# A change to a kernel

A Trainium2 kernel in Tile. Each change is traced through the code before it is run; then its result is given, and at the end why.

## The inputs

From the reference program:

~~~python
D_MODEL = 1024
BATCH = 1
SEQ = 512
DEPTH = 1
GDN_HEADS = 8
GDN_HEAD_DIM = 128
GDN_WIDTH = GDN_HEADS * GDN_HEAD_DIM
SSD_HEADS = 16
SSD_HEAD_DIM = 64
SSD_WIDTH = SSD_HEADS * SSD_HEAD_DIM
SSD_GROUPS = 2
SSD_STATE = 128
BC_WIDTH = SSD_GROUPS * SSD_STATE
MIX_WIDTH = GDN_WIDTH + SSD_WIDTH
CONV_K = 7
CHUNK = 64
N_EXPERTS = 16
EXPERT_FF = 512
EC_FACTOR = 2
EPS = 1e-6
DT_MIN = 1e-3
DT_MAX = 0.1
CONV_CH = 3 * GDN_WIDTH + SSD_WIDTH + 2 * BC_WIDTH
GATE_CH = GDN_WIDTH + SSD_WIDTH
SCALAR_CH = 4 * GDN_HEADS + 2 * SSD_HEADS
PROJ_OUT = CONV_CH + GATE_CH + SCALAR_CH
F32 = jnp.float32
DEPTH_2 = 2
N_META = 16
HEAD_DIM = 64
N_Q_HEADS = 8
N_KV_HEADS = 2
GROUP = N_Q_HEADS // N_KV_HEADS
ATTN_WIDTH = N_Q_HEADS * HEAD_DIM
KV_WIDTH = N_KV_HEADS * HEAD_DIM
WINDOW = 128
BLOCK = 128
CONV_CH_2 = D_MODEL // 2
CONV_WIDTH = 31
N_BUCKETS = 32
MAX_DISTANCE = 128
D_FF = 2816
N_EXPERTS_2 = 8
TOP_K = 2
D_EXPERT = 1408
N_DENSE = (DEPTH_2 + 1) // 2
N_MOE = DEPTH_2 // 2
def setup_inputs(seed=0):
    out = dict(first_inputs(seed))
    for name, value in second_inputs(seed + 1).items():
        if name != "x":
            out[name + "_2"] = value
    return out
def setup_inputs(seed=0):
    import zlib
    import numpy as np
    out = dict(_drawn_inputs(seed))
    spreads = {}
    factors = {'conv_b': 3.436,
     'gdn_norm_w': 4.659,
     'ssd_D': 6.439,
     'ssd_norm_w': 3.305,
     'norm2_w': 3.162,
     'conv_b_2': 7.308,
     'conv_ln_g_2': 8.0,
     'conv_ln_b_2': 8.0,
     'sinks_2': 21.462,
     'rel_bias_2': 3.278}
    for name, (base, spread) in spreads.items():
        noise = np.random.default_rng([zlib.crc32(name.encode()), seed]).standard_normal(out[name].shape)
        drawn = base * np.exp(spread * noise) if base else spread * noise
        out[name] = __import__('jax').numpy.asarray(drawn.astype(out[name].dtype))
    for name, factor in factors.items():
        out[name] = (out[name] * factor).astype(out[name].dtype)
    return out
~~~

## The kernel

This version passes the check below. Parts that the changes do not touch are left out, as marked.

~~~python
import math
from contextlib import ExitStack
import numpy as np
import concourse.bass as bass
import concourse.tile as tile
from concourse import mybir
F32 = mybir.dt.float32
F32R = mybir.dt.float32r
BF16 = mybir.dt.bfloat16
I32 = mybir.dt.int32
U32 = mybir.dt.uint32
AF = mybir.ActivationFunctionType
# ... lines 13 to 15 left out
P = 128
D = 1024
T = 512
NT = 4
KD = 8
# ... lines 21 to 23 left out
LN_EPS = 1e-5
# ... lines 25 to 81 left out
def rsqrt(k, v, n, p=P, col=False):
    nc = k.nc
    y = k.tiny.tile([P, n], F32, name="rs_y")
    q = k.tiny.tile([P, n], F32, name="rs_q")
    t = k.tiny.tile([P, n], I32, name="rs_t")
    nc.vector.tensor_scalar(t[:p], v.bitcast(I32), 1, None, op0=ALU.logical_shift_right)
    nc.vector.tensor_scalar(y[:p].bitcast(I32), t[:p], -1.0, float(0x5F3759DF), op0=ALU.mult, op1=ALU.add)
    if col:
        z = k.tiny.tile([P, n], F32, name="rs_z")
        nc.vector.tensor_scalar_mul(z[:p], v, -0.5)
    for _ in range(3):
        if col:
            nc.vector.scalar_tensor_tensor(q[:p], y[:p], y[:p], z[:p], op0=ALU.mult, op1=ALU.mult)
        else:
            nc.vector.tensor_tensor(q[:p], y[:p], y[:p], op=ALU.mult)
            nc.vector.scalar_tensor_tensor(q[:p], q[:p], -0.5, v, op0=ALU.mult, op1=ALU.mult)
        nc.vector.scalar_tensor_tensor(y[:p], q[:p], 1.5, y[:p], op0=ALU.add, op1=ALU.mult)
    return y[:p]
def split_w(k, raw, kc, w, tag="w"):
# ... lines 101 to 103 left out
    nc.scalar.activation(hi, raw, AF.Copy)
    (nc.gpsimd if k.lo_pool else nc.vector).tensor_tensor(lo, raw, hi.bitcast(F32), op=ALU.subtract)
    return hi, lo
def load_w(k, src):
    kc, w = src.shape[1:]
    raw = k.wp.tile([P, kc, w], F32, name="wraw", tag="wraw", bufs=3)
    k.nc.sync.dma_start(raw, src)
    return split_w(k, raw, kc, w)
def mm3(nc, out, wh, wl, ah, al, kc, ws=slice(None), ts=slice(None), first=True, last=True):
    n = 3 * kc
    j = 0
    for kk in range(kc):
        for w, a in ((wh, ah), (wh, al), (wl, ah)):
# ... lines 117 to 128 left out
def norm1(k, pool, ps):
# ... lines 130 to 134 left out
    with k.tc.tile_pool(name="n1", bufs=4) as tp:
        for c in range(NT):
            xt = tp.tile([P, D], F32, name="xt")
            nc.sync.dma_start(xt, k.i["x"][c * P:(c + 1) * P, :])
            sq = tp.tile([P, D], F32, name="sq", bufs=2)
# ... lines 140 to 142 left out
            nc.vector.tensor_scalar(v, ss, 1.0 / D, EPS, op0=ALU.mult, op1=ALU.add)
            r = rsqrt(k, v, 1)
            nt = tp.tile([P, D], F32, name="nt")
# ... lines 146 to 157 left out
    tag, bufs = k.mm[k.mmi]
    return ps.tile(shape, F32, name=name, tag=tag, bufs=bufs)
def proj_chunk(k, ps, nh, nl, src):
    w = src.shape[2]
    wh, wl = load_w(k, src)
    po = prod_bank(k, ps, [P, T], "po")
    mm3(k.nc, po[:w], wh, wl, nh, nl, KD)
    return po[:w]
def conv_silu(k, pool, po, ch, name, bufs=2, tag=None):
# ... lines 167 to 181 left out
def scal_stage(k, pool, tmp, ps, nh, nl):
# ... lines 183 to 217 left out
    nb = slice(0, 16)
    nc.vector.tensor_scalar(az[:, :, nb], z[:, :, nb], 0.0, None, op0=ALU.is_ge)
    nc.vector.tensor_tensor(az[:, :, nb], az[:, :, nb], e[:, :, nb], op=ALU.max)
    nc.vector.tensor_scalar_add(a[:, :, nb], e[:, :, nb], 1.0)
    nc.vector.reciprocal(a[:, :, nb], a[:, :, nb])
    nc.vector.tensor_tensor(xc, dtc, row(nA), op=ALU.mult)
    nc.vector.tensor_tensor(xc[:, :, nb], az[:, :, nb], a[:, :, nb], op=ALU.mult)
# ... lines 225 to 261 left out
def decay(k, pool, ps, d, r, bufs, want_eg=False, gb=4):
# ... lines 263 to 277 left out
def gdn_front(k, pool, ps, nh, nl, h, out):
# ... lines 279 to 298 left out
    rk = rsqrt(k, sk, NT)
# ... lines 300 to 346 left out
def gdn_pair(k, pool, ps, h0, fr, fill, store):
# ... lines 348 to 456 left out
        be = k.tiny.tile([P, NT], F32, name="be")
# ... lines 458 to 484 left out
        at = {(hi, di): step if di == 0 else NT - 1 - step for hi, di in sys}
# ... lines 486 to 517 left out
    for hi in range(2):
# ... lines 519 to 525 left out
        ro = rsqrt(k, vv, NT)
        on = pool.tile([P, NT, P], F32, name="on", tag="eg", bufs=2)
        nc.vector.tensor_tensor(on, op, bcol(ro, P), op=ALU.mult)
# ... lines 529 to 578 left out
def ssd_gate(k, pool, ps, nh, nl, g, out):
    nc = k.nc
    for half in range(2):
        ws = []
        for kh in range(2):
            raw = k.wp.tile([P, 2, 4, P], F32, name="zraw", tag="wraw", bufs=3)
            nc.sync.dma_start(raw, k.i["w_z"][g, half, kh])
            ws.append(split_w(k, raw.rearrange("p a k f -> p (a k) f"), KD, P))
# ... lines 587 to 602 left out
def ssd_group(k, pool, ps, g, fr, zs, fill, store):
# ... lines 604 to 611 left out
    for f in range(4):
        y = t4(f"y{f}")
        Db = k.D[:, g * 8 + 2 * f:g * 8 + 2 * f + 2]
# ... lines 615 to 629 left out
        py = ps.tile([P, NT, P], F32, name="py", tag="o", bufs=2)
# ... lines 631 to 685 left out
    r = rsqrt(k, vv, NT)
# ... lines 687 to 695 left out
def out_part(k, wk, ps, h, c0, n, hi, lo):
    nc = k.nc
    for f in range(KD):
        wh, wl = load_w(k, k.i["w_out"][f, c0 // 8][:, c0 % 8:c0 % 8 + n])
        po = prod_bank(k, ps, [P, T], "po2")
        j = 0
        for kk in range(n):
            for w, a in ((wh, hi), (wh, lo), (wl, hi)):
# ... lines 704 to 716 left out
    def tile(self, shape, dtype, name, tag=None, bufs=1):
        tag = tag or name
        return (self.b if tag in self.tags else self.a).tile(shape, dtype, name=name, tag=tag, bufs=bufs)
# ... lines 720 to 737 left out
def mixer(k, mixd, nx, open_h):
    nc, tc = k.nc, k.tc
    k.mm, k.mmi = BANKS, 0
    with ExitStack() as st:
# ... lines 742 to 751 left out
        k.D = row_load(k, big, k.i["ssd_D"], "Drow")
        nh, nl = norm1(k, big, ps)
        with tc.tile_pool(name="tp", bufs=1) as tp:
# ... lines 755 to 758 left out
        pool = Split(st.enter_context(tc.tile_pool(name="gdn", bufs=1)),
                     st.enter_context(tc.tile_pool(name="gdn2", bufs=1)),
# ... lines 761 to 768 left out
        with tc.tile_pool(name="gdnb", bufs=1) as k.pb:
# ... lines 770 to 793 left out
        wk = st.enter_context(tc.tile_pool(name="ssx", bufs=1))
# ... lines 795 to 824 left out
        def weights():
            for kk in range(4):
                raw = k.wp.tile([P, 2, 512], F32, name="wraw", tag="wraw", bufs=3)
                nc.sync.dma_start(raw, k.i["w_out_end"][kk])
                for q in range(2):
# ... lines 830 to 832 left out
                    nc.scalar.activation(hi, raw[:, q], AF.Copy)
                    nc.gpsimd.tensor_tensor(lo, raw[:, q], hi.bitcast(F32), op=ALU.subtract)
# ... lines 835 to 871 left out
        for c in range(NT):
            for q in range(2):
                po = ps.tile([P, T], F32, name="po3", tag="g", bufs=4)
                j = 0
                for kk in range(4):
                    wh, wl = wt[kk, q]
                    for a, w in ((hi, wh), (lo, wh), (hi, wl)):
# ... lines 879 to 882 left out
            junk = k.wp.tile([P, D], F32, name="junkr", tag="wlo")
# ... lines 884 to 886 left out
            nc.vector.tensor_scalar(vr, ss, 1.0 / D, EPS, op0=ALU.mult, op1=ALU.add)
            r = rsqrt(k, vr, 1)
# ... lines 889 to 908 left out
        self.slots = [p for p, n in pools for _ in range(n)]
        self.i = 0
    def tile(self):
        p = self.slots[self.i % len(self.slots)]
        self.i += 1
        return p.tile([P, 2048], F32, name="we", bufs=self.slots.count(p))
# ... lines 915 to 924 left out
def expert_choice(k, h1, nx, lg, pool_a, n_a, hm):
# ... lines 926 to 928 left out
    with ExitStack() as st:
# ... lines 930 to 938 left out
        with ExitStack() as s2:
            rp = s2.enter_context(tc.tile_pool(name="ecr", bufs=1))
            wk = s2.enter_context(tc.tile_pool(name="ecrw", bufs=2))
# ... lines 942 to 944 left out
            aff = rp.tile([P, NT, NE], F32, name="aff")
# ... lines 946 to 954 left out
            work = rp.tile([NE, T], F32, name="work")
            nc.vector.tensor_copy(work, pa)
            top = rp.tile([NE, 2, CAP], F32, name="top")
            ti = rp.tile([NE, CAP], U32, name="topi")
# ... lines 959 to 965 left out
            pair = rp.tile([NE, 8], F32, name="pair")
            nc.vector.tensor_reduce(pair, id_[:NE, :NE].rearrange("p (r e) -> p r e", e=2), axis=AX.X, op=ALU.add)
            odd = rp.tile([NE, 2], F32, name="odd")
            nc.vector.tensor_reduce(odd, id_[:NE, :NE].rearrange("p (r e) -> p e r", e=2), axis=AX.X, op=ALU.add)
            spread = rp.tile([NE, 2, 2, CAP], F32, name="spread")
# ... lines 971 to 978 left out
        with ExitStack() as s2:
            yp = s2.enter_context(tc.tile_pool(name="ecy", bufs=1))
            wk = s2.enter_context(tc.tile_pool(name="ecyw", bufs=2))
            ps = s2.enter_context(tc.tile_pool(name="ps4", bufs=1, space=PSUM))
            def gather(r):
                xg = wk.tile([P, D], F32, name="exg", bufs=2)
# ... lines 985 to 989 left out
            for r in range(8):
# ... lines 991 to 1000 left out
                oh = wk.tile([P, T], F32R, name="eoh", bufs=3)
                nc.vector.tensor_scalar(oh, iot, si[:, r:r + 1], None, op0=ALU.is_equal)
# ... lines 1003 to 1034 left out
                ohs.append(oh)
# ... lines 1036 to 1062 left out
def row_stats(k, src, mv):
# ... lines 1064 to 1068 left out
    nc.vector.bn_aggr(mv, stt[:p, :n, :].rearrange("p a b -> p (a b)"))
def norm_scale(k, mv, eps):
    nc = k.nc
    p, c = mv.shape[:2]
    v = k.tiny.tile([P, c], F32, name="nsv")
    nc.vector.tensor_scalar_add(v[:p], mv[:, :, 1], eps)
    r = rsqrt(k, v[:p], c, p)
    m = k.tiny.tile([P, c], F32, name="nsm")
    nc.vector.scalar_tensor_tensor(m[:p], mv[:, :, 0], -1.0, r, op0=ALU.mult, op1=ALU.mult)
    return r, m[:p]
def layer_norm_rows(k, wk, src, dst, g, b, eps, p=P):
# ... lines 1080 to 1084 left out
    mv = k.tiny.tile([P, 2], F32, name="bmv")
    nc.vector.bn_aggr(mv[:p], stt[:p, :n // 512, :].rearrange("p a b -> p (a b)"))
    v = k.tiny.tile([P, 1], F32, name="bv1")
    nc.vector.tensor_scalar_add(v[:p], mv[:p, 1:2], eps)
    r = rsqrt(k, v[:p], 1, p)
    if g is None:
        nc.vector.tensor_scalar(dst, src, mv[:p, 0:1], r, op0=ALU.subtract, op1=ALU.mult)
        return
    t = wk.tile([P, n], F32, name="lnt", bufs=2)
    nc.vector.tensor_scalar(t[:p], src, mv[:p, 0:1], r, op0=ALU.subtract, op1=ALU.mult)
    nc.gpsimd.tensor_tensor(t[:p], t[:p], g[:p], op=ALU.mult)
    nc.vector.tensor_tensor(dst, t[:p], b[:p], op=ALU.add)
class Between:
    def __init__(self, k, pool, n, h1):
        self.k, self.h1 = k, h1
        a, b = (pool.tile([P, 2048], F32, name="we", bufs=n) for _ in range(2))
        self.rows = a[:, :D], a[:, D:], b[:, :D]
        self.junk = b[:, D:]
        for t, n in zip(self.rows, ("final_norm_w", "emb_ln_g_2", "emb_ln_b_2")):
            src = k.i[n]
            k.nc.sync.dma_start(t, bass.AP(tensor=src.tensor, offset=src.offset, ap=[[0, P], [1, D]]))
# ... lines 1106 to 1112 left out
    def chunk(self, c, src):
# ... lines 1114 to 1119 left out
        mv = k.tiny.tile([P, 2], F32, name="bmv")
        row_stats(k, x, mv)
        v = k.tiny.tile([P, 1], F32, name="bv")
        nc.vector.tensor_scalar(v, ss, LN_EPS / D, LN_EPS * EPS, op0=ALU.mult, op1=ALU.add)
        nc.vector.tensor_tensor(v, v, mv[:, 1:2], op=ALU.add)
        s = rsqrt(k, v, 1, P, True)
        nc.vector.scalar_tensor_tensor(x, x, mv[:, 0:1], g, op0=ALU.subtract, op1=ALU.mult)
# ... lines 1127 to 1150 left out
def expand_bias(k, tp, ps, tag, bufs):
# ... lines 1152 to 1155 left out
    oh = tp.tile([33, 640], F32, name="bkt")
    nc.scalar.dma_start(oh, k.i["buckets"])
    ext = tp.tile([NH2, 640], F32, name="ext")
    for c in range(2):
        pe = ps.tile([NH2, 320], F32, name="pe", tag=tag, bufs=bufs)
        nc.tensor.matmul(pe, rel, oh[:, c * 320:(c + 1) * 320], start=True, stop=True)
# ... lines 1162 to 1180 left out
def ln_rows(k, x, g, b, st, pool_add=False):
    nc = k.nc
    p = x.shape[0]
    mv = k.tiny.tile([P, 2], F32, name="lmv")
    nc.vector.bn_aggr(mv[:p], st.rearrange("p a b -> p (a b)"))
    v = k.tiny.tile([P, 1], F32, name="lnv")
    nc.vector.tensor_scalar_add(v[:p], mv[:p, 1:2], LN_EPS)
    r = rsqrt(k, v[:p], 1, p, True)
    nc.vector.scalar_tensor_tensor(x, x, mv[:p, 0:1], g[:p], op0=ALU.subtract, op1=ALU.mult)
# ... lines 1190 to 1205 left out
class RowsOut:
    def __init__(self, k, ps, wo, src, kn, bufs):
        self.k, self.ps, self.wo, self.src, self.kn, self.bufs = k, ps, wo, src, kn, bufs
        self.wt = {}
    def load(self, q, am=None):
        for _ in self.steps(q, am):
            pass
    def steps(self, q, am=None):
# ... lines 1214 to 1217 left out
        for k0 in range(0, kn, 4):
            raws = []
            for ka in range(k0, min(k0 + 4, kn), 2):
                w = min(2, kn - ka)
                raw = k.wp.tile([P, 2, 512], F32, name="wraw", tag="wraw", bufs=3)
                nc.sync.dma_start(raw[:, :w], self.src[ka:ka + w, :, q * 512:(q + 1) * 512].rearrange("k p c -> p k c"))
                for a in range(w):
                    hi = self.wo.tile([P, 512], F32R, name="woh", bufs=self.bufs)
                    lo = self.wo.tile([P, 512], F32R, name="wol", bufs=self.bufs)
                    nc.scalar.activation(hi, raw[:, a], AF.Copy)
                    nc.vector.tensor_tensor(lo, raw[:, a], hi.bitcast(F32), op=ALU.subtract)
                    wt.append((hi, lo))
                    raws.append(raw[:, a])
                yield
            if am is not None:
                for i, raw in enumerate(raws):
                    self.meta_mm(am, k0 + i, raw, k0 == 0, k0 + i + 4 >= kn)
# ... lines 1235 to 1238 left out
    def run(self, ah, al, h, scale, m0=0, am=None, hm=None, wk=None, done=None):
        k, nc, kn, ps = self.k, self.k.nc, self.kn, self.ps
        sts = k.tiny.tile([P, NT + 1, 2, 6], F32, name="rst", bufs=1)
        for q in range(2):
            qs = slice(q * 512, (q + 1) * 512)
            if q not in self.wt:
                self.load(q, am)
            elif am is not None:
                self.pm = ps.tile([P, 512], F32, name="pmeta", tag="t", bufs=2)
                for kk in range(kn):
                    for j in range(2):
                        self.meta_mm(am, kk, self.wt[q][kk][j].bitcast(F32), kk < 4 and j == 0, kk + 4 >= kn and j == 1)
            if am is not None:
                ms = wk.tile([P, 512], F32, name="msum", bufs=1)
                nc.scalar.activation(ms, self.pm, AF.Copy)
                pr = ps.tile([NM, 512], F32, name="pmr", tag="t", bufs=2)
                nc.tensor.matmul(pr, k.c["sel32"], ms, start=True, stop=True)
                nc.vector.scalar_tensor_tensor(hm[:, qs], hm[:, qs], scale, pr, op0=ALU.mult, op1=ALU.add)
                if done:
                    nc.vector.bn_stats(sts[:NM, NT, q, :], hm[:, qs])
                if q and done:
                    done(NT, sts[:NM, NT])
            for c in range(NT):
                po = ps.tile([P, 512], F32, name="pro", tag="d", bufs=2)
                sl = slice(m0 + c * P, m0 + (c + 1) * P)
                j = 0
                for kk in range(kn):
                    wh, wl = self.wt[q][kk]
                    for a, w in ((ah, wh), (al, wh), (ah, wl)):
                        nc.tensor.matmul(po, a[kk][:, sl], w, start=j == 0, stop=j == 3 * kn - 1)
                        j += 1
                hc = h[:, c, qs]
                nc.vector.scalar_tensor_tensor(hc, hc, scale, po, op0=ALU.mult, op1=ALU.add)
                if done:
                    nc.vector.bn_stats(sts[:, c, q, :], hc)
                if q and done:
                    done(c, sts[:, c])
def seg(ap, n):
    return ap.rearrange("p (a b) -> p a b", a=2) if n == L else ap.rearrange("p (a b) -> p a b", a=1)
def lin(k, ps, blocks, ah, al, n, tag="mm", bufs=3, base=0):
# ... lines 1279 to 1283 left out
    nb = len(blocks)
    for bi, (wh, wl) in enumerate(blocks):
        kn = wh.shape[1]
        for a in range(na):
            c0 = base + a * w
            mm3(nc, po[:, a, :w], wh, wl, ah[:, kc:kc + kn], al[:, kc:kc + kn], kn, ts=slice(c0, c0 + w),
                first=bi == 0, last=bi == nb - 1)
# ... lines 1291 to 1294 left out
        self.k, self.wk, self.ps, self.qT, self.kT, self.vt, self.vm, self.oT = k, wk, ps, qT, kT, vt, vm, oT
# ... lines 1296 to 1336 left out
        k, nc, ps, wk = self.k, self.k.nc, self.ps, self.wk
# ... lines 1338 to 1371 left out
        of = os_.rearrange("p h d -> p (h d)")
# ... lines 1373 to 1375 left out
        k, nc, ps, wk, qT, kT, snk = self.k, self.k.nc, self.ps, self.wk, self.qT, self.kT, self.snk
# ... lines 1377 to 1410 left out
        of = os_.rearrange("p h d -> p (h d)")
# ... lines 1412 to 1415 left out
def mix_layer(k, h, hm, hh, hl, layer, finish):
# ... lines 1417 to 1423 left out
    with ExitStack() as st:
# ... lines 1425 to 1432 left out
        slot = lambda nm, shape, tag: ma.tile(shape, F32, name=nm, tag=tag)
# ... lines 1434 to 1485 left out
        at = Attention(k, mb, ps, layer, qT, kT, vt, vm, oT, n, score)
# ... lines 1487 to 1494 left out
        def conv_norm():
            ch = ma.tile([P, 4, n], F32R, name="ch", tag="s0")
            for c0, w in [(m0 + c * P, P) for c in range(NT)] + ([(0, NM)] if m0 else []):
# ... lines 1498 to 1501 left out
                layer_norm_rows(k, mb, pt[:w].rearrange("p f i -> p (f i)"), cn[:w], None, None, LN_EPS, w)
# ... lines 1503 to 1538 left out
        oh = ma.tile([P, 4, n], F32R, name="oh", tag="s1")
        ol = ma.tile([P, 4, n], F32R, name="ol", tag="s2")
        for f in range(4):
            nc.scalar.activation(oh[:, f, :], oT[:, f, :], AF.Copy)
            nc.vector.tensor_tensor(ol[:, f, :], oT[:, f, :], oh[:, f, :].bitcast(F32), op=ALU.subtract)
# ... lines 1544 to 1550 left out
        gb = ma.tile([P, 2, D], F32, name="l1gb", tag="oT")
        for j, nm in enumerate(("ln1_g_2", "ln1_b_2")):
            src = k.i[nm][layer]
            nc.scalar.dma_start(gb[:, j], bass.AP(tensor=src.tensor, offset=src.offset, ap=[[0, P], [1, D]]))
# ... lines 1555 to 1558 left out
        br = {"o": (oh, ol), "c": (ch, cl)}
# ... lines 1560 to 1578 left out
        out.run(mh, ml, h, ALPHA, m0, am, hm, wo, done)
# ... lines 1580 to 1588 left out
def ffn(k, h, hm, hh, hl, finish):
    nc, tc = k.nc, k.tc
    n = L
    with ExitStack() as st:
        pool = st.enter_context(tc.tile_pool(name="ff", bufs=1))
        wk = st.enter_context(tc.tile_pool(name="ffw", bufs=2))
        ps = st.enter_context(tc.tile_pool(name="ps6", bufs=1, space=PSUM))
        g = row_load(k, pool, k.i["ln2_g_2"][0], "l2g")
        b = row_load(k, pool, k.i["ln2_b_2"][0], "l2b")
        am = pool.tile([P, 11, 32], F32, name="fam")
        nc.gpsimd.memset(am, 0.0)
        end = finish(ps)
        late = []
        def done(c, stats):
            ln_rows(k, hm if c == NT else h[:, c, :], g, b, stats)
            late.append(c)
        for half in range(2):
            fh = pool.tile([P, 11, n], F32R, name="fh")
            fl = pool.tile([P, 11, n], F32R, name="fl")
            out = RowsOut(k, ps, pool, k.i["ffn_w_down_2"][half], 11, 11)
            first = out.steps(0)
            for j in range(11):
                c = half * 11 + j
                pg = lin(k, ps, [load_w(k, k.i["ffn_w_gate_2"][c])], hh, hl, n, "mm", 2)
                sg = wk.tile([P, n], F32, name="fsg")
                nc.scalar.activation(seg(sg, n), pg, AF.Silu)
                pu = lin(k, ps, [load_w(k, k.i["ffn_w_up_2"][c])], hh, hl, n, "mm", 2)
                nc.vector.tensor_tensor(seg(sg, n), pu, seg(sg, n), op=ALU.mult)
                nc.gpsimd.tensor_copy(am[:, j, 0:NM], sg[:, 0:NM])
                nc.scalar.activation(fh[:, j, :], sg, AF.Copy)
                nc.vector.tensor_tensor(fl[:, j, :], sg, fh[:, j, :].bitcast(F32), op=ALU.subtract)
                if j > 4:
                    next(first, None)
            out.run([fh[:, j, :] for j in range(11)], [fl[:, j, :] for j in range(11)], h, 1.0 if half else ALPHA, NM, am, hm, wk, done if half else None)
        for c in late:
            end(c)
NE2 = 8
NF2 = 11
class Route:
    def __init__(self, k, pool, dp, h):
        self.k, self.h = k, h
        self.hx = dp.tile([T, D], F32, name="hx")
        self.wr = par_load(k, pool, k.i["router_2"], "mowr")
        self.v8 = pool.tile([P, NT, 8], F32, name="v8")
        self.i8 = pool.tile([P, NT, 8], U32, name="i8")
    def finish(self, ps):
        k, nc, h = self.k, self.k.nc, self.h
        id_ = k.c["ident"]
        def end(c):
            nc.scalar.dma_start(self.hx[c * P:(c + 1) * P, :], h[:, c, :])
            hT = k.wp.tile([P, KD, P], F32, name="mohT", tag="whi")
            for q in range(2):
                pt = tok_T(nc, ps, [h[:, c, (q * 4 + f) * P:(q * 4 + f + 1) * P] for f in range(4)], id_)
                if q:
                    nc.vector.tensor_copy(hT[:, 4:8], pt)
                else:
                    nc.scalar.activation(hT[:, 0:4], pt, AF.Copy)
            pl = ps.tile([NE2, P], F32, name="plr", tag="t", bufs=2)
            for f in range(KD):
                nc.tensor.matmul(pl, self.wr[:, f, :], hT[:, f, :], start=f == 0, stop=f == KD - 1)
            lgT = k.tiny.tile([NE2, P], F32, name="lgT2", bufs=1)
            nc.vector.tensor_copy(lgT, pl)
            lg = ps.tile([P, NE2], F32, name="lg2", tag="t", bufs=2)
            nc.tensor.transpose(lg, lgT, id_[:NE2, :NE2])
            nc.vector.max(self.v8[:, c, :], lg)
            nc.vector.max_index(self.i8[:, c, :], self.v8[:, c, :], lg)
        return end
def moe(k, h, out, rt):
    nc, tc = k.nc, k.tc
    id_ = k.c["ident"]
    with ExitStack() as st:
        rp = st.enter_context(tc.tile_pool(name="mor", bufs=3))
        kp = st.enter_context(tc.tile_pool(name="mok", bufs=1))
        wp = st.enter_context(tc.tile_pool(name="mow", bufs=2))
        wk = st.enter_context(tc.tile_pool(name="mowk", bufs=2))
        dp = st.enter_context(tc.tile_pool(name="mod", bufs=1, space=bass.MemoryType.DRAM))
        ps = st.enter_context(tc.tile_pool(name="ps7", bufs=1, space=PSUM))
        Y = dp.tile([2 * T + 2 * P, D], F32, name="Ymoe")
        hx, v8, i8 = rt.hx, rt.v8, rt.i8
        g = row_load(k, kp, k.i["ln2_g_2"][1], "mog")
        b = row_load(k, kp, k.i["ln2_b_2"][1], "mob")
        iob = kp.tile([P, 256], F32, name="iob")
        nc.gpsimd.iota(iob, pattern=[[1, 256]], base=0, channel_multiplier=0, allow_small_or_imprecise_dtypes=True)
        ids = kp.tile([P, NT, NE2, 4], BF16, name="ids")
        idf = kp.tile([P, NT, 2], F32, name="idf")
        row = kp.tile([P, 2], F32, name="mrow")
        nc.gpsimd.iota(row, pattern=[[P, 2]], base=2 * T, channel_multiplier=1, allow_small_or_imprecise_dtypes=True)
        nc.gpsimd.iota(idf[:, :, 0], pattern=[[0, NT]], base=0, channel_multiplier=1, allow_small_or_imprecise_dtypes=True)
        nc.gpsimd.iota(idf[:, :, 1], pattern=[[P, NT]], base=0, channel_multiplier=0, allow_small_or_imprecise_dtypes=True)
        nc.vector.tensor_copy(ids[:, :, :, 0:2], idf[:, :, None, :].to_broadcast([P, NT, NE2, 2]))
        nc.gpsimd.memset(ids[:, :, :, 3:4], 1.0)
        def fetch(e, j):
            raw = rp.tile([P, KD, 2 * P], F32, name="mraw")
            nc.sync.dma_start(raw, k.i["moe_gu"][e, j])
            rawd = rp.tile([P, D], F32, name="mrawd")
            nc.sync.dma_start(rawd, k.i["moe_d"][e, j])
            return raw, rawd
        ahead_w = [fetch(0, 0)]
        hs = []
        for c in range(NT):
            tag, bufs = ("mxg", 3) if c < 3 else ("mxg2", 1)
            hs.append(wk.tile([P, 2, D], F32R, name="mhs", tag=tag, bufs=bufs))
            nc.scalar.activation(hs[c][:, 0], h[:, c], AF.Copy)
            nc.gpsimd.tensor_tensor(hs[c][:, 1], h[:, c], hs[c][:, 0].bitcast(F32), op=ALU.subtract)
        ej = kp.tile([P, 2, NT], F32, name="ej")
        nc.vector.tensor_copy(ej.rearrange("p j c -> p c j"), i8[:, :, 0:2])
        m = kp.tile([P, 2, NT, NE2], F32, name="mj")
        for j in range(2):
            nc.vector.tensor_tensor(m[:, j], k.c["iota"][:, None, 0:NE2].to_broadcast([P, NT, NE2]),
                                    bcol(ej[:, j, :], NE2), op=ALU.is_equal)
        sel = kp.tile([P, NT, NE2], F32, name="mosel")
        nc.vector.tensor_tensor(sel, m[:, 0], m[:, 1], op=ALU.add)
        nc.vector.tensor_scalar_mul(ids[:, :, :, 2:3], m[:, 1, :, :, None], float(T))
        before = kp.tile([P, NT + 1, NE2], F32, name="before")
        nc.vector.memset(before[:, 0, :], 0.0)
        for c in range(NT):
            nc.vector.tensor_tensor(before[:, c + 1, :], before[:, c, :], sel[:, c, :], op=ALU.add)
        pp = ps.tile([P, NT + 1, NE2], F32, name="ppm", tag="t", bufs=2)
        nc.tensor.matmul(pp, k.c["ones"], before, start=True, stop=False)
        nc.tensor.matmul(pp[:, 0:NT, :], k.c["trif"], sel, start=False, stop=True)
        cnt = kp.tile([1, NE2], I32, name="cnt")
        nc.vector.tensor_copy(cnt, pp[0:1, NT, :])
        key = kp.tile([P, NT, NE2], F32, name="key")
        nc.vector.tensor_tensor(key, pp[:, 0:NT, :], sel, op=ALU.mult)
        nc.vector.tensor_scalar_add(key, key, -1.0)
        def indices(e, b0, idx):
            oh = wk.tile([P, NT, 2 * P], BF16, name="moh")
            kk = key[:, :, e]
            if b0:
                kb = k.tiny.tile([P, NT], F32, name="kb")
                nc.vector.tensor_scalar_add(kb, kk, -float(b0 * P))
                kk = kb
            nc.vector.tensor_tensor(oh, iob[:, None, :].to_broadcast([P, NT, 2 * P]), bcol(kk, 2 * P), op=ALU.is_equal)
            pi = ps.tile([P, 2, 4], F32, name="pidx", tag="t", bufs=2)
            for bb in range(2):
                for c in range(NT):
                    nc.tensor.matmul(pi[:, bb, :], oh[:, c, bb * P:(bb + 1) * P], ids[:, c, e, :],
                                     start=c == 0, stop=c == NT - 1)
            fi = k.tiny.tile([P, 2, 2], F32, name="fidx")
            nc.vector.tensor_reduce(fi[:, :, 0], pi[:, :, 0:2], axis=AX.X, op=ALU.add)
            nc.vector.tensor_reduce(fi[:, :, 1], pi[:, :, 0:3], axis=AX.X, op=ALU.add)
            pad = k.tiny.tile([P, 2], F32, name="ipad")
            nc.vector.tensor_scalar(pad, pi[:, :, 3], 0.0, None, op0=ALU.is_equal)
            nc.vector.tensor_tensor(pad, pad, row, op=ALU.mult)
            nc.vector.tensor_tensor(fi[:, :, 1], fi[:, :, 1], pad, op=ALU.add)
            nc.vector.tensor_copy(idx, fi)
        def idx_tile(name):
            return kp.tile([P, 2, 2], U32, name=name)
        def x_rows(tag="mxg", bufs=3):
            return wk.tile([P, 2, D], F32, name="mxg", tag=tag, bufs=bufs)
        def gather(idx, xg):
            for bb in range(2):
                nc.gpsimd.indirect_dma_start(out=xg[:, bb, :], out_offset=None, in_=hx,
                                             in_offset=bass.IndirectOffsetOnAxis(ap=idx[:, bb, 0:1], axis=0))
        def features(x, xg, nb):
            xh, xl = x
            for q in range(2):
                for bb in range(nb):
                    pt = tok_T(nc, ps, [xg[:, bb, (q * 4 + f) * P:(q * 4 + f + 1) * P] for f in range(4)], id_)
                    dst = (slice(None), slice(q * 4, q * 4 + 4), slice(bb * P, (bb + 1) * P))
                    nc.scalar.activation(xh[dst], pt, AF.Copy)
                    nc.vector.tensor_tensor(xl[dst], pt, xh[dst].bitcast(F32), op=ALU.subtract)
        def x_tiles():
            return [wk.tile([P, KD, 2 * P], F32R, name=n, bufs=2) for n in ("mxh", "mxl")]
        def load(raw, rawd):
            wh = wp.tile([P, KD, 2 * P], F32R, name="mwh")
            wl = wp.tile([P, KD, 2 * P], F32R, name="mwl")
            for q in range(2):
                qs = slice(q * 4, q * 4 + 4)
                nc.scalar.activation(wh[:, qs], raw[:, qs], AF.Copy)
                nc.vector.tensor_tensor(wl[:, qs], raw[:, qs], wh[:, qs].bitcast(F32), op=ALU.subtract)
            dh = wp.tile([P, D], F32R, name="mdh")
            dl = wp.tile([P, D], F32R, name="mdl")
            nc.scalar.activation(dh, rawd, AF.Copy)
            nc.gpsimd.tensor_tensor(dl, rawd, dh.bitcast(F32), op=ALU.subtract)
            return wh, wl, dh, dl
        def run(e, idx, x, nb, ahead={}, early=()):
            n = nb * P
            xh, xl = x
            py = [ps.tile([P, 2, 512], F32, name="py2", tag="y", bufs=2) for _ in range(nb)]
            def down(j, hh, hl, dh, dl):
                for bb in range(nb):
                    sl = slice(bb * P, (bb + 1) * P)
                    for q in range(2):
                        qs = slice(q * 512, (q + 1) * 512)
                        for i, (a, w) in enumerate(((hh, dh), (hh, dl), (hl, dh))):
                            nc.tensor.matmul(py[bb][:, q, :], a[:, sl], w[:, qs], start=j == 0 and i == 0,
                                             stop=j == NF2 - 1 and i == 2)
            late = None
            for j in range(NF2):
                wh, wl, dh, dl = load(*(early[j] if j < len(early) else fetch(e, j)))
                hh = wk.tile([P, 2 * P], F32R, name="mhh")
                hl = wk.tile([P, 2 * P], F32R, name="mhl")
                hg = wk.tile([P, 2 * P], F32, name="mhg")
                if nb == 2:
                    pg = ps.tile([P, 2, 2 * P], F32, name="pgm", tag="gu", bufs=2)
                    for gu in range(2):
                        gs = slice(gu * P, (gu + 1) * P)
                        i = 0
                        for w, a in ((wh, xh), (wh, xl), (wl, xh)):
                            for f in range(KD):
                                pe = nc.tensor.matmul(pg[:, gu, :], w[:, f, gs], a[:, f, :], start=i == 0, stop=i == 3 * KD - 1)
                                i += 1
                    nc.scalar.activation(hg, pg[:, 0, :], AF.Silu)
                    nc.vector.tensor_tensor(hg, hg, pg[:, 1, :], op=ALU.mult)
                    src = hg
                else:
                    pg = ps.tile([P, 2 * P], F32, name="pgm", tag="gu", bufs=2)
                    i = 0
                    for a, w in ((xh, wh), (xl, wh), (xh, wl)):
                        for f in range(KD):
                            pe = nc.tensor.matmul(pg, a[:, f, 0:P], w[:, f, :], start=i == 0, stop=i == 3 * KD - 1)
                            i += 1
                    nc.scalar.activation(hg[:, 0:P], pg[:, 0:P], AF.Silu)
                    nc.vector.tensor_tensor(hg[:, 0:P], hg[:, 0:P], pg[:, P:], op=ALU.mult)
                if late is not None:
                    down(*late)
                if nb == 1:
                    src = ps.tile([P, P], F32, name="pth", tag="t", bufs=2)
                    nc.tensor.transpose(src, hg[:, 0:P], id_)
                act = nc.scalar.activation(hh[:, :n], src[:, :n], AF.Copy)
                dve = nc.vector.tensor_tensor(hl[:, :n], src[:, :n], hh[:, :n].bitcast(F32), op=ALU.subtract)
                late = j, hh, hl, dh, dl
                if j in ahead:
                    with tc.issue_after(pe.ins), tc.issue_after(act.ins), tc.issue_after(dve.ins):
                        ahead[j]()
            down(*late)
            for bb in range(nb):
                ys = wk.tile([P, D], F32, name="mys")
                nc.scalar.activation(ys[:, 0:512], py[bb][:, 0, :], AF.Copy)
                nc.vector.tensor_copy(ys[:, 512:], py[bb][:, 1, :])
                put = nc.gpsimd.indirect_dma_start(
                    out=Y, out_offset=bass.IndirectOffsetOnAxis(ap=idx[:, bb, 1:2], axis=0), in_=ys, in_offset=None)
                if bb:
                    tc.declare_no_dep(put.ins, first.ins, reason="rows of other slots")
                first = put
        x = x_tiles()
        oh = wk.tile([P, NT, 2 * P], F32R, name="mohf", bufs=1)
        nc.vector.tensor_tensor(oh, iob[:, None, :].to_broadcast([P, NT, 2 * P]), bcol(key[:, :, 0], 2 * P), op=ALU.is_equal)
        for f in range(KD):
            pt = ps.tile([P, 2, 2 * P], F32, name="pxg", tag="t", bufs=2)
            for part in range(2):
                for c in range(NT):
                    nc.tensor.matmul(pt[:, part], hs[c][:, part, f * P:(f + 1) * P], oh[:, c], start=c == 0, stop=c == NT - 1)
            nc.scalar.activation(x[0][:, f], pt[:, 0], AF.Copy)
            nc.vector.tensor_copy(x[1][:, f], pt[:, 1])
        idx = [idx_tile(f"idx{e}") for e in range(NE2)]
        gj = kp.tile([P, 2, NT], F32, name="gj")
        ed = kp.tile([P, NT], F32, name="ed")
        nc.vector.tensor_tensor(ed, v8[:, :, 1], v8[:, :, 0], op=ALU.subtract)
        nc.scalar.activation(ed, ed, AF.Exp)
        nc.vector.tensor_scalar_add(gj[:, 0, :], ed, 1.0)
        nc.vector.reciprocal(gj[:, 0, :], gj[:, 0, :])
        nc.vector.tensor_mul(gj[:, 1, :], ed, gj[:, 0, :])
        cnts = [nc.values_load(cnt[0:1, e:e + 1], min_val=0, max_val=T,
                               skip_runtime_bounds_check_because="a count of at most T tokens") for e in range(NE2)]
        xg = {1: x_rows()}
        for e in range(NE2):
            xn, ahead = None, {}
            if e + 1 < NE2:
                xn = x_tiles()
            if e + 2 < NE2:
                xg[e + 2] = x_rows()
                if e:
                    gather(idx[e + 2], xg[e + 2])
            def one_step():
                indices(1, 0, idx[1])
                gather(idx[1], xg[1])
            def half_way(e=e, xn=xn):
                features(xn, xg[e + 1], 2)
                if e == 0:
                    indices(2, 0, idx[2])
                    gather(idx[2], xg[2])
                    indices(0, 0, idx[0])
                    for c in range(NT):
                        nc.gpsimd.tensor_scalar(h[:, c, :], h[:, c, :], ALPHA, None, op0=ALU.mult)
                if e + 3 < NE2:
                    indices(e + 3, 0, idx[e + 3])
            if e == 0:
                ahead[0] = one_step
            if e + 1 < NE2:
                ahead[NF2 // 2] = half_way
            args = ahead, ahead_w if e == 0 else ()
            with tc.If(cnts[e] > P) as one:
                with tc.If(cnts[e] > 2 * P) as two:
                    run(e, idx[e], x, 2, *args)
                    more, xm = idx_tile(f"idxm{e}"), x_rows("mxg2", 1)
                    indices(e, 2, more)
                    gather(more, xm)
                    features(x, xm, 2)
                    run(e, more, x, 2)
                with two.Else():
                    run(e, idx[e], x, 2, *args)
            with one.Else():
                run(e, idx[e], x, 1, *args)
            x = xn
        mv = kp.tile([P, NT, 2], F32, name="momv")
        for c in range(NT):
            hc = h[:, c, :]
            yg = wk.tile([P, 2, D], F32, name="mxg", bufs=3)
            for j, eng in ((0, nc.scalar), (1, nc.sync)):
                eng.dma_start(yg[:, j, :], Y[j * T + c * P:j * T + (c + 1) * P, :])
            for j in range(2):
                nc.vector.scalar_tensor_tensor(hc, yg[:, j, :], gj[:, j, c:c + 1], hc, op0=ALU.mult, op1=ALU.add)
            row_stats(k, hc, mv[:, c, :])
            r, nmr = norm_scale(k, mv[:, c:c + 1, :], LN_EPS)
            if c in (0, 2):
                nc.scalar.activation(hc, hc, AF.Identity, bias=nmr, scale=r)
                nc.gpsimd.tensor_tensor(hc, hc, g, op=ALU.mult)
                nc.vector.tensor_tensor(hc, hc, b, op=ALU.add)
            else:
                nc.vector.scalar_tensor_tensor(hc, hc, mv[:, c, 0:1], g, op0=ALU.subtract, op1=ALU.mult)
                nc.vector.scalar_tensor_tensor(hc, hc, r, b, op0=ALU.mult, op1=ALU.add)
            nc.sync.dma_start(out[0, c * P:(c + 1) * P, :], hc)
def chunk_w(w, kc=None):
    K, F = w.shape
    return np.ascontiguousarray(w.reshape(K // P, P, F // P, P).transpose(2, 1, 0, 3))
def cols(v):
    return np.ascontiguousarray(v.reshape(-1, P).T)
def layout(a):
    o = {"consts": BASE, "consts_mix": MIX}
    w = a["w_in"][0]
    o["x"] = a["x"][0]
    o["w_in"] = chunk_w(w[:, :5632])
    o["w_scal"] = np.ascontiguousarray(w[:, 6656:].reshape(KD, P, 64).transpose(1, 0, 2))
    o["w_z"] = np.ascontiguousarray(chunk_w(w[:, 5632:6656]).reshape(2, 2, 2, P, 2, 4, P).transpose(0, 1, 4, 3, 2, 5, 6))
    o["norm1_w"] = cols(a["norm1_w"][0])
    o["conv_w"] = np.ascontiguousarray(a["conv_w"][0].reshape(7, 36, P).transpose(2, 1, 0))
    o["conv_b"] = cols(a["conv_b"][0])
    o["gdn_norm_w"] = a["gdn_norm_w"][0].reshape(P, 1)
    o["ssd_norm_w"] = cols(a["ssd_norm_w"][0])
    o["ssd_D"] = a["ssd_D"][0]
    o["w_out"] = np.ascontiguousarray(chunk_w(a["w_out"][0]).reshape(KD, P, 2, KD, P).transpose(0, 2, 1, 3, 4))
    o["w_out_end"] = a["w_out"][0, 12 * P:].reshape(4, P, 2, 512)
    o["norm2_w"] = a["norm2_w"][0]
    o["w_router"] = np.ascontiguousarray(a["w_router"][0].reshape(KD, P, 16).transpose(1, 0, 2))
    for n in ("w_gate", "w_up"):
        o[n] = np.ascontiguousarray(a[n][0].reshape(16, 2, 4, P, 512).transpose(0, 1, 3, 2, 4)).reshape(16, 2, P, 2048)
    o["w_down"] = np.ascontiguousarray(a["w_down"][0].reshape(16, 2, 2, P, D).transpose(0, 1, 3, 2, 4)).reshape(16, 2, P, 2048)
    o["final_norm_w"] = a["final_norm_w"]
    for n in ("emb_ln_g_2", "emb_ln_b_2", "meta_tokens_2"):
        o[n] = a[n]
    o["buckets"] = BUCKETS
    o["rel_bias_2"] = a["rel_bias_2"]
    o["sinks_2"] = a["sinks_2"]
    w = a["w_in_2"]
    o["w_in_2"] = np.stack([chunk_w(w[i]) for i in range(2)])
    kk = w[:, :, 512:640].reshape(2, D, 2, 64)
    o["w_k_2"] = np.stack([np.stack([chunk_w(np.concatenate([kk[i, :, j]] * 2, 1))[0] for j in range(2)])
                           for i in range(2)])
    for n in ("w_attn_proj_2", "w_conv_proj_2"):
        o[n] = np.stack([chunk_w(a[n][i]) for i in range(2)])
    o["w_out_rows_2"] = a["w_out_2"].reshape(2, KD, P, D)
    o["conv_dw_2"] = np.ascontiguousarray(a["conv_dw_2"].reshape(2, 31, 4, P).transpose(0, 3, 2, 1))
    for n in ("conv_b_2", "conv_ln_g_2", "conv_ln_b_2"):
        o[n] = np.stack([cols(a[n][i]) for i in range(2)])
    for n in ("ln1_g_2", "ln1_b_2", "ln2_g_2", "ln2_b_2"):
        o[n] = a[n]
    for n in ("ffn_w_gate_2", "ffn_w_up_2"):
        o[n] = chunk_w(a[n][0])
    o["ffn_w_down_2"] = a["ffn_w_down_2"][0].reshape(2, 11, P, D)
    o["router_2"] = np.ascontiguousarray(a["router_2"][0].reshape(KD, P, NE2).transpose(1, 0, 2))
    gu = np.stack([a[n][0].reshape(NE2, KD, P, NF2, P) for n in ("moe_w_gate_2", "moe_w_up_2")], 4)
    o["moe_gu"] = np.ascontiguousarray(gu.transpose(0, 3, 2, 1, 4, 5)).reshape(NE2, NF2, P, KD, 2 * P)
    o["moe_d"] = a["moe_w_down_2"][0].reshape(NE2, NF2, P, D)
    for n in ("gdn_dt_bias", "ssd_dt_bias", "gdn_A_log", "ssd_A_log"):
        o[n] = a[n][0].reshape(-1, 1)
    return o
def body(tc, ins, out):
    k = Ctx()
    k.tc, k.nc, k.i = tc, tc.nc, ins
    pool = lambda st, name, **kw: st.enter_context(tc.tile_pool(name=name, **{"bufs": 1, **kw}))
    with ExitStack() as st:
        setup(k, st)
        dp = pool(st, "dp", space=bass.MemoryType.DRAM)
        mixd = dp.tile([8, P, T], F32, name="mixd")
        nx = dp.tile([T, D], F32, name="nx")
        k.dext = dp.tile([NH2, P, 640], F32, name="dext")
        ec = ExitStack()
        def open_h():
            h = pool(st, "hp", side="right").tile([P, NT, D], F32, name="h")
            k.rt = Route(k, pool(st, "rt", side="right"), dp, h)
            k.hm = pool(st, "hmp", side="right").tile([NM, D], F32, name="hm")
            return h, pool(ec, "lgp", side="right").tile([P, NT, 16], F32, name="lg")
        with ExitStack() as s1:
            k.tiny = pool(s1, "tiny", bufs=3)
            k.wp = pool(s1, "wp", bufs=2)
            h, lg = mixer(k, mixd, nx, open_h)
        with ec:
            k.tiny = pool(ec, "tiny2", bufs=3)
            expert_choice(k, h, nx, lg, pool(ec, "ecwa", side="right"), 7, k.hm)
        rt, hm = k.rt, k.hm
        k.tiny = pool(st, "tiny3", bufs=3)
        with ExitStack() as s1:
# ... lines 1983 to 1987 left out
            with tc.tile_pool(name="psf", bufs=1, space=PSUM) as ps:
# ... lines 1989 to 1991 left out
            new = halves()
            mix_layer(k, h, hm, hh, hl, 0, to_features(k, h, hm, *new))
            hh, hl = new
            new = halves()
            ffn(k, h, hm, hh, hl, to_features(k, h, hm, *new))
            hh, hl = new
            mix_layer(k, h, hm, hh, hl, 1, rt.finish)
        moe(k, h, out, rt)
def kernel(**inputs):
# ... lines 2001 to 2008 left out
    out = nc.dram_tensor("out_0_dram", (1, T, D), F32, kind="ExternalOutput").ap()
# ... lines 2010 to 2013 left out
~~~

## The check

Each version is built for the chip and then run in the instruction-level simulator with its race detector on. The run must end, and the outputs must be finite and agree with the reference within bounds. A version can fail by a data race, a semaphore race, a deadlock, NaN or inf, wrong values, a read of memory that it has not written, or a refusal by the build. The simulator fills memory that was never written with NaN and refuses most reads of bytes that still belong to an earlier tile. Tile gives a tile its slot at its first write; tiles of one tag take their slots in the order in which the code first writes them, while other ready work may be reordered; a deadlock over slots is found when the kernel is built. The race detector takes semaphore waits and drains, with what follows from them, as order. Queue order serves between TensorE's matmuls and transposes, except in the row-tile case below; on another engine it does not order a compute instruction's write after an earlier compute instruction's read, whatever the distance. It also counts as data races, when nothing orders them, two engines on one PSUM bank and 32-partition quadrant, reads included; two matmuls from different row tiles of one tiling mode into one bank and quadrant; and two Pool instructions in which different Q7 cores both read or both write the same 16 partitions, the cores being counted from each operand's start partition. A wait on an engine's compute instruction covers its earlier compute instructions. Most reads of SBUF or PSUM bytes last written under another tensor's name are refused, padding included.

## Change 1, to the kernel above

~~~diff
--- before.py
+++ after.py
@@ -1677,16 +1677,18 @@
         nc.gpsimd.iota(idf[:, :, 1], pattern=[[P, NT]], base=0, channel_multiplier=0, allow_small_or_imprecise_dtypes=True)
         nc.vector.tensor_copy(ids[:, :, :, 0:2], idf[:, :, None, :].to_broadcast([P, NT, NE2, 2]))
         nc.gpsimd.memset(ids[:, :, :, 3:4], 1.0)
-        def fetch(e, j):
-            raw = rp.tile([P, KD, 2 * P], F32, name="mraw")
+        def raw_tiles(tag, bufs):
+            return (rp.tile([P, KD, 2 * P], F32, name="mraw", tag="raw" + tag, bufs=bufs),
+                    rp.tile([P, D], F32, name="mrawd", tag="rawd" + tag, bufs=bufs))
+        def fetch(e, j, tiles=None):
+            raw, rawd = tiles or raw_tiles("", 3)
             nc.sync.dma_start(raw, k.i["moe_gu"][e, j])
-            rawd = rp.tile([P, D], F32, name="mrawd")
             nc.sync.dma_start(rawd, k.i["moe_d"][e, j])
             return raw, rawd
-        ahead_w = [fetch(0, 0)]
+        start = fetch(0, 0, raw_tiles("0", 1))
         hs = []
         for c in range(NT):
-            tag, bufs = ("mxg", 3) if c < 3 else ("mxg2", 1)
+            tag, bufs = (("mxg", 2), ("mxg", 2), ("mxg2", 1), ("mxh", 2))[c]
             hs.append(wk.tile([P, 2, D], F32R, name="mhs", tag=tag, bufs=bufs))
             nc.scalar.activation(hs[c][:, 0], h[:, c], AF.Copy)
             nc.gpsimd.tensor_tensor(hs[c][:, 1], h[:, c], hs[c][:, 0].bitcast(F32), op=ALU.subtract)
@@ -1712,7 +1714,7 @@
         nc.vector.tensor_tensor(key, pp[:, 0:NT, :], sel, op=ALU.mult)
         nc.vector.tensor_scalar_add(key, key, -1.0)
         def indices(e, b0, idx):
-            oh = wk.tile([P, NT, 2 * P], BF16, name="moh")
+            oh = wk.tile([P, NT, 2 * P], BF16, name="moh", bufs=1)
             kk = key[:, :, e]
             if b0:
                 kb = k.tiny.tile([P, NT], F32, name="kb")
@@ -1734,7 +1736,7 @@
             nc.vector.tensor_copy(idx, fi)
         def idx_tile(name):
             return kp.tile([P, 2, 2], U32, name=name)
-        def x_rows(tag="mxg", bufs=3):
+        def x_rows(tag="mxg", bufs=2):
             return wk.tile([P, 2, D], F32, name="mxg", tag=tag, bufs=bufs)
         def gather(idx, xg):
             for bb in range(2):
@@ -1762,7 +1764,7 @@
             nc.scalar.activation(dh, rawd, AF.Copy)
             nc.gpsimd.tensor_tensor(dl, rawd, dh.bitcast(F32), op=ALU.subtract)
             return wh, wl, dh, dl
-        def run(e, idx, x, nb, ahead={}, early=()):
+        def run(e, idx, x, nb, ahead={}, first_w=None):
             n = nb * P
             xh, xl = x
             py = [ps.tile([P, 2, 512], F32, name="py2", tag="y", bufs=2) for _ in range(nb)]
@@ -1776,7 +1778,7 @@
                                              stop=j == NF2 - 1 and i == 2)
             late = None
             for j in range(NF2):
-                wh, wl, dh, dl = load(*(early[j] if j < len(early) else fetch(e, j)))
+                wh, wl, dh, dl = load(*(first_w if j == 0 and first_w else fetch(e, j)))
                 hh = wk.tile([P, 2 * P], F32R, name="mhh")
                 hl = wk.tile([P, 2 * P], F32R, name="mhl")
                 hg = wk.tile([P, 2 * P], F32, name="mhg")
@@ -1866,9 +1868,12 @@
                     indices(e + 3, 0, idx[e + 3])
             if e == 0:
                 ahead[0] = one_step
+            new = raw_tiles("0", 1) if e + 1 < NE2 else None
+            if new:
+                ahead[2] = lambda e=e, new=new: fetch(e + 1, 0, new)
             if e + 1 < NE2:
                 ahead[NF2 // 2] = half_way
-            args = ahead, ahead_w if e == 0 else ()
+            args = ahead, start
             with tc.If(cnts[e] > P) as one:
                 with tc.If(cnts[e] > 2 * P) as two:
                     run(e, idx[e], x, 2, *args)
@@ -1881,11 +1886,11 @@
                     run(e, idx[e], x, 2, *args)
             with one.Else():
                 run(e, idx[e], x, 1, *args)
-            x = xn
+            x, start = xn, new
         mv = kp.tile([P, NT, 2], F32, name="momv")
         for c in range(NT):
             hc = h[:, c, :]
-            yg = wk.tile([P, 2, D], F32, name="mxg", bufs=3)
+            yg = wk.tile([P, 2, D], F32, name="mxg", bufs=2)
             for j, eng in ((0, nc.scalar), (1, nc.sync)):
                 eng.dma_start(yg[:, j, :], Y[j * T + c * P:j * T + (c + 1) * P, :])
             for j in range(2):
~~~

### Trace

1. The diff, hunk by hunk.
 - `raw_tiles(tag, bufs)`: pool `rp` gets tags `raw`/`rawd` (3 slots) and `raw0`/`rawd0` (1 slot). `fetch` can take ready tiles. `start = fetch(0, 0, raw_tiles("0", 1))` replaces `ahead_w`.
 - `hs` tags become `mxg`, `mxg`, `mxg2`, `mxh`.
 - `moh` goes from 2 slots to 1.
 - `x_rows` default goes from 3 slots to 2.
 - `run` takes `first_w`; at j = 0 it loads `first_w` instead of fetching.
 - Loop over `e`: `new = raw_tiles("0", 1)`, `ahead[2]` fetches weights (e+1, 0) into `new`, `args = ahead, start`, then `x, start = xn, new`.
 - The final `yg` goes to `bufs=2` on `mxg`.

2. Operands and shapes. `raw` is [128, 8, 256] F32, 8192 bytes per partition, and `rawd` is 4096, as before. The `hs` tile is [128, 2, 1024] F32R, 8192 bytes; the `mxh` tile is [128, 8, 256] F32R, also 8192. The sharing costs nothing, and no engine changes. The DMAs still go to SBUF from `nc.sync`. Closed.

3. Space, in bytes per partition. `rp`: 4 × 12288 = 49152. `wp`: 2 × 24576 = 49152. `wk`: `mxg` 16384, `mxg2` 8192, `mxh` 16384, `mxl` 16384, `moh` 2048, `mohf` 4096, `mhh`, `mhl` and `mhg` 2048 each, `mys` 8192, in all 77824. `kp`: `mog` and `mob` 8192, `iob` 1024, the small ones about 1664, so 10880. `h` 16384, `hm` 4096, `rt` 512. Sum 208000. The Trainium skill's SBUF page gives about 208 KiB usable, 212992, so about 4992 remain for `tiny3` and the constants of `setup`. Those two are left out in part. The change itself adds 12288 − 8192 − 2048 = 2048. Space is tight but cannot be decided from the printed lines.

4. `mxg` with two slots: can `xg` starve? First writes in code order: `hs[0]`, `hs[1]`, then `xg[1]` in `one_step` (e = 0, j = 0), `xg[2]` in `half_way` (e = 0, j = 5). `hs` is last read by the `pxg` matmuls, before the loop, so both slots are free before the first `If`. At e = 1, `gather(idx[e + 2], xg[e + 2])` stands outside the `If` and writes `xg[3]` into the slot of `xg[1]`, whose last read is `features(xn, xg[e + 1], 2)` in e = 0, in whichever branch. At e = 2, `xg[4]` takes the slot of `xg[2]`, read in e = 1. At e = 5, `xg[7]` takes the slot of `xg[5]`, read in e = 4. At most two are live. The final `yg` tiles follow the last of them. Closed by the line `if e:` with the gather ahead of the `If`.

5. `mxh` with `hs[3]`: `hs[3]` takes one slot and `x` of e = 0 the other. The `pxg` loop writes `x[0]` while later matmuls still read `hs[3]`, in different slots. `xn` for e = 1 is first written in `half_way` of e = 0, when the slot of `hs[3]` has been free since before the `If`. For e = 2 the slot is that of `x` for e = 0, whose readers all lie in e = 0's blocks. Closed. `mxg2`: `hs[2]` ends before `xm` of any branch. Closed.

6. `moh` with one slot: each `indices` call writes `oh`, its eight matmuls read it, and nothing later does. Calls in different branches make different tiles, each finished within its own call. At e = 0, `half_way` calls `indices(2..)`, `indices(0..)` and `indices(3..)` one after another; each waits for the previous matmuls, which need nothing from the later call. Closed.

7. Data of `new`: in each of the three branches the first `run` receives `ahead`, reaches j = 2 and fetches `moe_gu[e + 1, 0]` and `moe_d[e + 1, 0]`. Whichever branch executes, `start` of the next expert is filled. The second `run(e, more, x, 2)` has no `first_w`, so it fetches for itself. At e = 7 `new` is `None` and nothing is prefetched. Values are right if the slots can be had.

8. Slot of `raw0`, e = 0. `start` takes the only slot by the `fetch` before the loop. Its readers are the `load(*(first_w ...))` lines at j = 0. Python emits them three times, since `*args` is passed to `run` in the `two` body, in `two.Else()` and in `one.Else()`. All three sets of readers (ScalarE, VectorE and GpSimd reads) refer to the same `start` tile.

9. When can the slot be given to `new`? The first write of `new` in code order is in the `two` body at j = 2, through `ahead[2]`. It needs `start` released. Tile makes one release per tile, and it depends on all accessors. The accessors in `two.Else()` and `one.Else()` are emitted after the whole `two` body. An `If` body is scheduled as a discrete unit, so those readers cannot be brought forward into it.

10. The cycle by hand. The DMA for `new` inside the `two` body waits for the release of `start`; that release waits for the loads of `start` in the two `Else` bodies; those bodies come only after the `two` body is scheduled, and that body holds the DMA for `new`. With one slot there is no other place for `new`.

11. Could `issue_after` or another buffer break it? The three `issue_after` contexts only add edges on the TensorE, ScalarE and VectorE queues, and the fetch runs on `nc.sync`. Tag `raw` has three slots of its own but `new` cannot use them, as its tag is `raw0`. Could a release take place per branch? No printed line shows this, and the stated release depends on all accessors.

12. How the earlier code avoids the same chain: its `ahead_w` tile was also read in all three branches, but its tag had three slots, and slots come from the free pool. With one held, the fetches for j = 1, 2, 3 go round on the other two. The `xg` and `xn` tiles written inside the `If` use slots freed before it (steps 4 and 5). The `raw0` case is the only one where a tile written inside a branch needs the slot of a tile read in the sibling branches.

13. Races: the `raw0` reuse, where it is allowed, is ordered by Tile's semaphores, and no manual waits change. `declare_no_dep` still concerns only `Y`. No new PSUM access appears. Closed.

14. Weighing. Data, shapes, and the other reduced tags close. Space has a margin of about 4992 bytes for parts left out, so a refusal for space is possible but unproven. The slot cycle of steps 8 to 10 does not depend on the input counts or on scheduling, and arises at e = 0 when the build schedules the first branch. The forecast is a deadlock over the `raw0`/`rawd0` slot, found at build.

Verdict before the run: it deadlocks (chance of passing: 17 in 100).

### Result

The version deadlocked.

~~~text
DeadlockException: Deadlock detected!
Tile mraw_20289 (needed by I-20550, InstDMACopy from kernel.py::1685) is waiting for a slot of tag 'raw0' of pool 'mor' (bufs=1); all of that tag's slots are held by mraw_20084.
Tile mrawd_20290 (needed by I-20551, InstDMACopy from kernel.py::1686) is waiting for a slot of tag 'rawd0' of pool 'mor' (bufs=1); all of that tag's slots are held by mrawd_20085.
If the tiles on a line above must be live at the same time, raise bufs= for their tag or give some of them another tag.
  line 2015, in kernel: with tile.TileContext(nc) as tc:
~~~

## Trying a fix

Steps 8 to 10 found it: `mraw_20289` and `mrawd_20290`, the `new` of line 1685 and 1686, wait for `raw0` and `rawd0`, held by `start`. A second slot supplies the overlap; taking it from `raw`/`rawd` spares the 12288 bytes that step 3's margin lacks.

~~~diff
--- before.py
+++ after.py
@@ -1682,9 +1682,9 @@
                     rp.tile([P, D], F32, name="mrawd", tag="rawd" + tag, bufs=bufs))
         def fetch(e, j, tiles=None):
-            raw, rawd = tiles or raw_tiles("", 3)
+            raw, rawd = tiles or raw_tiles("", 2)
             nc.sync.dma_start(raw, k.i["moe_gu"][e, j])
             nc.sync.dma_start(rawd, k.i["moe_d"][e, j])
             return raw, rawd
-        start = fetch(0, 0, raw_tiles("0", 1))
+        start = fetch(0, 0, raw_tiles("0", 2))
         hs = []
         for c in range(NT):
@@ -1869,5 +1869,5 @@
             if e == 0:
                 ahead[0] = one_step
-            new = raw_tiles("0", 1) if e + 1 < NE2 else None
+            new = raw_tiles("0", 2) if e + 1 < NE2 else None
             if new:
                 ahead[2] = lambda e=e, new=new: fetch(e + 1, 0, new)
~~~

`new` takes the second slot while `start` keeps the first through all three branches; the following expert's `new` comes after that whole `If`, when the first is free. The streamed tiles alternate over two slots, each read only by its own `load`, so no new cycle forms. Pool `rp` stays at 49152 bytes. The remaining risk is the total of 208000 plus the left-out constants and `tiny3`, which the deadlock may have hidden. Chance of passing: 80 in 100.

The patched version passed the check.

The pass confirms that a second slot for `raw0` and `rawd0` ends the deadlock, and that the space total, unchanged from the failing version, fits; the patched version was not run on a chip. The patch cures the fault and keeps the prefetch. It gives up the third `raw`/`rawd` slot for streamed weights. Another place to mend is `raw_tiles`: one shared tag with four slots takes the same space; this was not run.

## Why change 1 failed

A tile gets its slot at its first write; when all of the tag's slots are held, it gets one only once a tile that holds one has been released, and the release depends on all accessors, those in sibling branches included. The check's description gives the first write and the message shows the wait for the holder; the rule of the release is step 9's, and the message bears it out. Before the change `ahead_w` was also read in three branches, but its tag had three slots, so later fetches used the other two.

On a chip. The build stops while the instructions are being ordered, so no program exists and nothing reaches a chip.

The trace in hindsight. Steps 8 to 10 decided it, and they hold. The sums in step 3 recount to 208000 bytes and a growth of 2048. The space doubt of steps 3 and 14 rested on left-out `setup` lines and `tiny3`; the pass of the patched version, with the same total, settles it. Step 11 left open whether a release could happen per branch; the message answers it, since the slot was still held.

To carry over. When a tile is first written in an `If` body, check whether every slot of its tag is held by a tile that is still accessed after that body, in an `Else` body or later. If so, and for each such holder that access is in an `Else` body of that `If` or of one around it, or depends on work of the `If`, the write cannot get a slot while the body is being ordered, and the build finds a deadlock.
